# A change to a kernel

A Trainium2 kernel in raw Bass. Each change is traced through the code before it is run; then its result is given, and at the end why.

## The inputs

From the reference program:

~~~python
D_MODEL = 2048
BATCH = 1
SEQ = 512
DEPTH = 1
CHUNK = 64
Q_BLOCK = 128
ROPE_THETA = 10000.0
EPS = 1e-6
MIX_WIDTH = D_MODEL
HEAD_DIM = 128
A_WIDTH = MIX_WIDTH // 2
B_WIDTH = MIX_WIDTH - A_WIDTH
A_HEADS = A_WIDTH // HEAD_DIM
B_HEADS = B_WIDTH // HEAD_DIM
IDX_HEADS = 16
IDX_DIM = 64
TOPK_MAX = 256
SPLITS = (A_WIDTH, A_WIDTH, A_WIDTH, A_WIDTH, IDX_HEADS * IDX_DIM, IDX_DIM, IDX_HEADS,
          B_WIDTH, B_WIDTH, B_WIDTH, B_WIDTH)
N_IN = sum(SPLITS)
DEPTH_2 = 2
SB_HEADS = 8
SB_HEAD_DIM = 128
SB_WIDTH = SB_HEADS * SB_HEAD_DIM
POOL_WINDOWS = (2, 4, 8, 16)
POOL_GROUPS = len(POOL_WINDOWS)
POOL_WIDTH = D_MODEL - SB_WIDTH
POOL_GROUP_DIM = POOL_WIDTH // POOL_GROUPS
MIX_WIDTH_2 = SB_WIDTH + POOL_WIDTH
EVEN_IN = 4 * SB_WIDTH + 2 * POOL_WIDTH
BLOCK_Q = 128
RWKV_HEAD_DIM = 64
RWKV_HEADS = D_MODEL // RWKV_HEAD_DIM
DECAY_LORA = 96
ICLR_LORA = 96
GN_EPS = 64e-5
L2_EPS = 1e-12
LN_EPS = 1e-5
DEEPNORM_ALPHA = (2 * DEPTH_2) ** 0.25
def setup_inputs(seed=0):
    out = dict(first_inputs(seed))
    for name, value in second_inputs(seed + 1).items():
        if name != "x":
            out[name + "_2"] = value
    return out
def setup_inputs(seed=0):
    import zlib
    import numpy as np
    out = dict(_drawn_inputs(seed))
    spreads = {}
    factors = {'ada_b': 4.129,
     'norm_g': 8.0,
     'q_norm_g': 8.0,
     'k_norm_g': 8.0,
     'idx_k_norm_g': 8.0,
     'hgrn_lb_logits': 8.0,
     'hgrn_norm_g': 8.0,
     'ev_pool_scale_2': 4.14,
     'od_w1_2': 8.0,
     'od_w2_2': 8.0,
     'od_a0_2': 8.0,
     'od_k_k_2': 36.091,
     'od_k_a_2': 6.318,
     'od_gn_w_2': 6.85,
     'od_gn_b_2': 25.707}
    for name, (base, spread) in spreads.items():
        noise = np.random.default_rng([zlib.crc32(name.encode()), seed]).standard_normal(out[name].shape)
        drawn = base * np.exp(spread * noise) if base else spread * noise
        out[name] = jnp.asarray(drawn.astype(out[name].dtype))
    for name, factor in factors.items():
        out[name] = (out[name] * factor).astype(out[name].dtype)
    return out
~~~

## The kernel

This version passes the check below. Parts that the changes do not touch are left out, as marked.

~~~python
import math
from contextlib import ExitStack
import numpy as np
import concourse.bass as bass
from concourse import mybir
F32 = mybir.dt.float32
F32R = mybir.dt.float32r
I32 = mybir.dt.int32
ACT = mybir.ActivationFunctionType
ALU = mybir.AluOpType
AX = mybir.AxisListType
P = 128
# ... lines 13 to 24 left out
CH = 64
# ... lines 26 to 80 left out
def wait(eng, sem, value):
    if not isinstance(value, int) or value > 0:
        eng.wait_ge(sem, value)
def tile(buf, i):
    return buf[:, bass.ds(i * SEQ, SEQ)]
def build(nc, xT, positions, cols_d, mats_d, causal_i_d, rows_d, band_d, wpool_d, lora_d, lora1_d, kw_d, ada_d, gate_d, w_d, out):
    ctx = ExitStack()
    with ctx:
# ... lines 89 to 98 left out
        at = (nc.sbuf_base + 31) // 32 * 32
# ... lines 100 to 172 left out
        S = {}
# ... lines 174 to 177 left out
        for name in ("sq", "stat", "sd", "roped", "scores", "masked", "expd", "probs", "pt_t",
# ... lines 179 to 1161 left out
                nc.vector.tensor_tensor(SP_LO, sp, SP_HI.bitcast(F32), ALU.subtract).then_inc(sk("sp"), 1)
# ... lines 1163 to 1310 left out
        def rate_pe(pe, n, k):
# ... lines 1312 to 1317 left out
            for i in (range(2) if k == 1 else range(2, np_) if k == 2 else ()):
                if i == 2:
                    pe.wait_ge(s("prep_act"), pairs[0] + 1)
                for j in range(2):
                    at, to = slice(j * w + i * P, j * w + (i + 1) * P), spare(n)[:, 2 * (i % 2) + j, :]
                    th, tl = (a[:, j * SEQ:(j + 1) * SEQ] for a in (TWA_HI, TWA_LO))
                    nc.tensor.matmul(to, LW_HI(2 * w)[:, at], th, start=True, stop=False)
                    nc.tensor.matmul(to, LW_HI(2 * w)[:, at], tl, start=False, stop=False)
                    m = nc.tensor.matmul(to, LW_LO(2 * w)[:, at], th, start=False, stop=True)
# ... lines 1327 to 1416 left out
            pairs, V, STT = KEY_PAIRS[n], nc.vector.tensor_tensor, nc.vector.scalar_tensor_tensor
            if k == 1:
                for i in range(len(pairs)):
                    dve.wait_ge(s("prep_act"), key_act_done(n, IN_KK, i))
                    V(unit(i, U_SQ), unit(i, U_KK), unit(i, U_KK), ALU.mult).then_inc(s("prep_dve"), 1)
                for i in range(len(pairs)):
                    dve.wait_ge(s("prep_act"), key_act_done(n, IN_HI, i))
                    V(unit(i, U_SQ, True), unit(i, U_SQ), unit(i, U_HI, True).bitcast(F32), ALU.subtract
                      ).then_inc(s("prep_dve"), 1)
            elif k == 2:
                for i in range(len(pairs)):
                    dve.wait_ge(s("prep_act"), key_act_done(n, IN_NORM, i))
                    STT(unit(i, U_KK), unit(i, U_HI), 1.0 / L2_EPS, unit(i, U_KK), ALU.min, ALU.mult)
                for i in range(len(pairs)):
                    dve.wait_ge(s("prep_act"), key_act_done(n, IN_K2, i))
                    V(unit(i, U_SQ), unit(i, U_SQ), unit(i, U_KEY), ALU.mult)
                dve.drain()
                for i, q in enumerate(pairs):
                    V(unit(i, U_A), unit(i, U_A), unit(i, U_KK), ALU.mult)
                    STT(unit(i, U_R), unit(i, U_R), col("r_k", q), unit(i, U_SQ), ALU.mult, ALU.mult
                        ).then_inc(s("prep_dve"), 1)
            elif k == 3:
                for i in range(len(pairs)):
                    dve.wait_ge(s("prep_act"), key_act_done(n, IN_BHI, i))
                    V(unit(i, U_KEY, True), unit(i, U_R), unit(i, U_HI, True).bitcast(F32), ALU.subtract
                      ).then_inc(s("prep_dve"), 1)
        def key_store(pool, n):
            pairs = KEY_PAIRS[n]
            for i, q in enumerate(pairs):
                pool.wait_ge(s("prep_dve"), key_dve_done(n, IN_FACTORS, i))
                for m, u in enumerate((U_KK, U_A, U_SQ)):
                    pool.dma_start(facts_d[m, q], unit(i, u)).then_inc(s("prep_out"), 16)
            for i, q in enumerate(pairs):
                pool.wait_ge(s("prep_act"), key_act_done(n, IN_BONUS, i))
                pool.dma_start(facts_d[3, q], unit(i, U_HI)).then_inc(s("prep_out"), 16)
        def ws(i, n=1):
            buf, first = ((WS, 0) if i < 48 else (X, 48) if i < 64 else (RAW[0], 64) if i < 68 else (GATE[i - 68], i)
                          if i < 70 else (WK, 54))
            return buf[:, (i - first) * SEQ:(i - first + n) * SEQ]
        rows = lambda f: slice(f * CH, (f + 1) * CH)
        bank = lambda i: PJ[:, i, :] if i < 4 else AB[:, i - 4, :]
        banks = lambda i: PJ[:, i:i + 2, :] if i < 4 else AB[:, i - 4:i - 2, :]
        chan = lambda a, h, c: a[rows(h), c * CH:(c + 1) * CH]
        tok = lambda a, r, m, h: a[rows(r), (2 * m + h) * CH:(2 * m + h + 1) * CH]
        def both(i, j, part, at):
            buf, first = (WS, 0) if i < 48 else (X, 48)
            return buf.rearrange("p (u n) -> p u n", n=SEQ)[part, i - first:j - first + 1:j - i, at:at + CH]
        by_parity = lambda a: a.rearrange("p (m r n) -> p r m n", r=2, n=CH)
        by_head = lambda a: a.rearrange("p (m h n) -> p h m n", h=2, n=CH)
        quarter = lambda i, o: banks(i).rearrange("p b (m z) -> p b m z", z=P)[:, :, :, o:o + CH]
        each = lambda name: mat(name)[:, 0:CH].unsqueeze(1).to_broadcast([P, 2 * TB, CH]).rearrange(
            "p (b m) n -> p b m n", b=2)
        def kept(q):
            return 10 * ((q + 2) % 3)
        T_VT, T_DT, T_ET, T_KT, T_R1, T_RD, T_RE, T_RR, T_GS, T_BV = range(10)
        T_K, T_N, T_KE, T_Y, T_F, T_P, T_Q, T_X, T_W, T_N5, T_N6, T_GG, T_S, T_REFF = (
            30, 32, 33, 34, 36, 38, 39, 40, 41, 42, 43, 44, 45, 46)
        T_B, T_EN, T_O2, T_SOLVE, T_EB = 52, 53, 57, 60, 63
        T_BP, T_EBP, T_D, T_E = 68, 68, 69, 70
        AKK = lambda q: ws(54 + q % 2)
        LOGW = lambda q: TBL[:, SEQ:2 * SEQ] if q % 2 else ws(62)
        BONUS = lambda q: ws(71 if q % 2 else 56)
        T_O = lambda t: 58 + (t + 1) % 2
        RR_OF = lambda q: kept(q) + T_RR if q else T_O(1)
        K_OF = lambda q: T_K + q % 2 if q else T_O(0)
        N_OF = lambda q: (T_N if q % 2 else T_N + 15) if q else T_O2
        T_IN = lambda q: 48 if q % 2 == 0 else 64
        T_R, T_V, T_KK, T_K2 = range(4)
        YT = lambda v: ws(T_Y + v % 2)
        DEC = lambda q: SMALL[:, 80 + 8 * (q % 3):88 + 8 * (q % 3)]
        RSET = TBL[:, 0:SEQ]
        SOLVE_IN = [ws(T_SOLVE)[:, b * 256:(b + 1) * 256].rearrange("p (j i) -> p j i", i=BASE16) for b in range(2)]
        SOLVED = ws(T_SOLVE + 1)[:, 0:P].rearrange("p (c i) -> p c i", i=BASE16)
# ... lines 1490 to 1496 stand in the diff
        def token_done(q, i):
            return 4 * q + (1, 2, 3, 4)[i] if q == 0 else 4 * q + (2, 3, 1, 4)[i]
        def token_copied(q, i):
            return (1, 2, 3, 4)[i] if q == 0 else 5 * q + (1, 3, 0, 4)[i]
        def r1_copied(q):
            return min(5 * q + 7, 5 * PAIRS)
        EXP_DECAY, EXP_GROWTH, EXP_BEFORE = range(3)
        def exp_done(q, i):
            return 3 * q + ((1, 2, 3) if q < 2 else (2, 1, 3))[i]
        def early_loaded(q):
            return 64 * (q // 2 + 1)
        def late_loaded(q):
            return 48 if q < 2 else 64 * (q // 2) + 32
        def gate_loaded(q):
            return min(112 + 64 * (q // 2), 512)
        def load_early(eng, q):
            if q >= 2:
                eng.wait_ge(wv(f"in{q % 2}"), early_loaded(q - 2))
                eng.wait_ge(wv("factors"), 3 * (q - 2) + 2)
            for dst, a in ((LOGW(q), rates_d[q, 0]), (AKK(q), facts_d[1, q]), (ws(T_IN(q) + T_R), rkvg_d[0, q]),
                           (ws(T_IN(q) + T_KK), facts_d[0, q])):
                eng.dma_start(dst, a).then_inc(wv(f"in{q % 2}"), 16)
        def load_late(eng, q):
            if q >= 2:
                eng.wait_ge(wv(f"late{q % 2}"), gate_loaded(q - 4) if q >= 4 else late_loaded(q - 2))
                eng.wait_ge(wv("factors"), 3 * (q - 2) + 3)
                eng.wait_ge(wv("bv"), q - 1)
                eng.wait_ge(wv("tok"), token_done(q - 2, 2))
            for dst, a in ((ws(T_IN(q) + T_K2), facts_d[2, q]), (ws(T_IN(q) + T_V), rkvg_d[2, q]), (BONUS(q), facts_d[3, q])):
                eng.dma_start(dst, a).then_inc(wv(f"late{q % 2}"), 16)
        def load_gate(eng, q):
            if q == 4:
                eng.wait_ge(s("rk_stored"), 256)
            eng.wait_ge(wv(f"late{q % 2}"), late_loaded(q + 2) if q + 2 < PAIRS else gate_loaded(q - 2))
            wait(eng, wv("done"), q - 2)
            eng.dma_start(ws(kept(q) + T_GS), rkvg_d[3, q]).then_inc(wv(f"late{q % 2}"), 16)
        def by_row(a, r):
            return a.rearrange("(z y) -> z y", y=8 * DIAG)[:, r * 4 * DIAG:r * 4 * DIAG + CH * CH].rearrange(
                "z (p i) -> p z i", i=CH)
        def by_block(a):
            return a.rearrange("(x y) -> x y", y=DIAG)[:, 0:BASE16 * CH].rearrange("x (j i) -> x j i", i=CH)[
                :, :, 0:BASE16]
        def sp_blocks_out(sp, q):
            sp.wait_ge(wv("nt_sb"), q + 1)
            for r in range(2):
                sp.dma_start(by_row(n_d[q % 2], r), ws(N_OF(q))[rows(r)].rearrange("p (z i) -> p z i", i=CH)
                             ).then_inc(wv("n_out"), 16)
        def sp_blocks_in(sp, q):
# ... lines 1545 to 1558 stand in the diff
                sp.dma_start(by_block(y_d[v % 2])[:, g:BASE16:2, :], SOLVED[rows(g)]).then_inc(wv("y_out"), 16)
        def sp_solved_back(sp, v):
            sp.wait_ge(wv("y_out"), 32 * (v + 1))
            wait(sp, wv("pq"), 2 * (v - 1))
            for r in range(2):
                sp.dma_start(YT(v)[rows(r)].rearrange("p (z i) -> p z i", i=CH), by_row(y_d[v % 2], r)
                             ).then_inc(wv("y_in"), 16)
        def at(p, f, first=0):
# ... lines 1567 to 1577 stand in the diff
            nc.gpsimd.tensor_copy(ws(T_SOLVE + 1)[:, 0:P], mat("solve_init"))
            pool.wait_ge(wv("n_in"), 32 * (v + 1))
            n = SOLVE_IN[v % 2]
            for j in range(BASE16 - 1):
                c, w = j // 2 + 1, BASE16 - 1 - j
                nc.gpsimd.drain()
                P_TT(SCRATCH[:, 0:c, 0:w], n[:, j:j + 1, j + 1:].to_broadcast([P, c, w]),
                     SOLVED[:, 0:c, j:j + 1].to_broadcast([P, c, w]), ALU.mult)
# ... lines 1586 to 1593 stand in the diff
            for m in range(TB):
                i = nc.tensor.transpose(bank(b)[:, m * P:(m + 1) * P], ws(src)[:, m * P:(m + 1) * P], mat("ident"))
            i.then_inc(wv("tok"), 1)
        def pe_token_d(pe, q):
            pe.wait_ge(wv("factors"), 3 * q + 1)
            if q:
                pe.wait_ge(wv("tok_sb"), token_copied(q, 2))
            pe_token(pe, T_D, token_bank(q, 0))
        def pe_token_k(pe, q):
            if q:
                pe.wait_ge(wv("tok_sb"), r1_copied(q - 1))
            pe_token(pe, K_OF(q), 1)
        def pe_token_e(pe, q):
            pe.wait_ge(wv("factors"), 3 * q + 3)
            pe.wait_ge(wv("tok_sb"), token_copied(q, 1 if q else 2))
            pe_token(pe, T_E, 1)
        def pe_token_v(pe, q):
            pe.wait_ge(wv(f"late{q % 2}"), late_loaded(q))
            pe.wait_ge(wv("tok_sb"), token_copied(q - 1, 0) if q else token_copied(0, 1))
            for m in range(TB):
                i = nc.tensor.matmul(bank(token_bank(q, 2))[:, m * P:(m + 1) * P], ws(T_IN(q) + T_V)[:, m * P:(m + 1) * P],
                                     mat("center64"), start=True, stop=True)
            i.then_inc(wv("tok"), 1)
        def pe_pairs(pe, q, lhs, b, done):
            for m in range(TB):
                for r in range(2):
                    for h in range(2):
                        c = 2 * m + r
                        i = nc.tensor.matmul(bank(b + h)[rows(r), m * P:(m + 1) * P], chan(ws(lhs), h, c),
                                             both(RR_OF(q), K_OF(q), rows(h), c * CH), start=True, stop=True)
            i.then_inc(done, 1)
        def pe_nt(pe, q):
            pe.wait_ge(wv("factors"), 3 * q + 2)
            wait(pe, wv("oa_sb"), q - 2)
            pe_pairs(pe, q, T_D, 2, wv("nt"))
        def pe_bt(pe, q):
            pe_pairs(pe, q, T_E, 6, wv("bt"))
        def pe_r1(pe, q):
            pe.wait_ge(wv("masked"), 3 * q + 2)
            for m in range(TB):
                for h in range(2):
                    for r in range(2):
                        i = nc.tensor.matmul(tok(bank(1), r, m, h), tok(ws(T_KE), r, m, h),
                                             tok(ws(kept(q) + T_VT), r, m, h), start=True, stop=True)
            i.then_inc(wv("r1"), 1)
# ... lines 1639 to 1647 stand in the diff
                    for r in range(2):
                        i = nc.tensor.matmul(tok(bank(4), r, m, h), tok(ws(T_N6 if l else T_N5), r, m, h),
                                             tok(ws(T_X), r, m, h), start=True, stop=True)
            i.then_inc(wv("w"), 1)
        def pe_level_y(pe, v, l):
            pe.wait_ge(wv("w_sb"), 2 * v + l + 1)
            for m in range(TB):
                for h in range(2):
                    for r in range(2):
                        i = nc.tensor.matmul(tok(bank(4 if l else 5), r, m, h), tok(ws(T_W), r, m, h),
                                             tok(YT(v), r, m, h), start=True, stop=True)
            i.then_inc(wv("yup"), 1)
        def pe_pq(pe, t, f):
            if f == 0:
                pe.wait_ge(wv("inverse"), 3 * t + 3)
                wait(pe, wv("o"), t)
            for m in (2 * f, 2 * f + 1):
                for h in range(2):
                    for r in range(2):
                        z = (m % 2) * 2 + h
                        i = nc.tensor.matmul(bank(f)[rows(r), z * P:(z + 1) * P], tok(YT(t), r, m, h),
                                             both(kept(t) + T_KT, kept(t) + T_R1, rows(r), (2 * m + h) * CH),
                                             start=True, stop=True)
            i.then_inc(wv("pq"), 1)
        def pe_fg(pe, t):
            pe.wait_ge(wv("pq_sb"), t + 1)
            pe.wait_ge(wv("masked"), 3 * min(t + 2, PAIRS))
            for m in range(TB):
                for h in range(2):
                    for r in range(2):
                        i = nc.tensor.matmul(bank(6 + r)[rows(h), m * P:(m + 1) * P], tok(ws(T_P), r, m, h),
                                             both(kept(t) + T_DT, kept(t) + T_RD, rows(r), (2 * m + h) * CH),
                                             start=True, stop=True)
            i.then_inc(wv("products"), 1)
        def pe_sums(pe, t, b, first, second, done):
            for m in range(TB):
                for h in range(2):
                    o = [bank(b + r)[rows(h), m * CH:(m + 1) * CH] for r in range(2)]
                    for r in range(2):
                        nc.tensor.matmul(o[r], tok(ws(first[0]), r, m, h), tok(ws(first[1]), r, m, h), start=True,
                                         stop=False)
                    for r in range(2):
                        i = nc.tensor.matmul(o[r], tok(ws(second[0]), r, m, h), tok(ws(second[1]), r, m, h),
                                             start=False, stop=True)
            i.then_inc(done, 1)
        def pe_gg(pe, t):
            k = kept(t)
            pe_sums(pe, t, 0, (k + T_ET, k + T_VT), (k + T_DT, T_Q), wv("products"))
        def pe_oa(pe, t):
            pe.wait_ge(wv("pq_sb"), t + 1)
            pe.wait_ge(wv("masked"), 3 * min(t + 2, PAIRS - 1) + 1)
            pe.wait_ge(wv("nt_sb"), min(t + 3, PAIRS))
            k = kept(t)
            pe_sums(pe, t, 2, (k + T_VT, k + T_RE), (T_Q, k + T_RD), wv("oa"))
        def state(c):
            return ws(T_GG)[:, 0:CH] if c == 1 else ws(T_S)[:, c * CH:(c + 1) * CH]
        def pe_hop(pe, t, c):
            if c == 1:
                pe.wait_ge(wv("fgr"), t + 1)
            else:
                pe.wait_ge(wv("st"), 6 * t + c - 1)
            if c < NCH - 1:
                nc.tensor.matmul(bank(6 + c % 2)[:, 0:CH], ws(T_F, 2)[:, c * P:(c + 1) * P], state(c), start=True,
                                 stop=True).then_inc(wv("hop"), 1)
            for h in range(2):
                i = nc.tensor.matmul(chan(bank(0), h, c), state(c)[rows(h), :], chan(ws(T_REFF), h, c), start=True,
                                     stop=True)
            if c == NCH - 1:
                i.then_inc(wv("hop"), 1)
        def pe_ovar(pe, t):
            pe.wait_ge(wv("osq"), t + 1)
            nc.tensor.matmul(bank(4), mat("mean64"), ws(T_O2), start=True, stop=True).then_inc(wv("ovar"), 1)
        def first_pe(pe, k):
            if k == 1:
                pe.wait_ge(evac_a, G_OUT3 - 1)
                pe.wait_ge(evac_d, G_OUT3 - 1)
                pe_token_d(pe, 0)
                pe_nt(pe, 0)
                pe_token_k(pe, 0)
            elif k == 2:
                pe.wait_ge(wv("tok_sb"), token_copied(0, 0))
                pe_token_v(pe, 0)
        def first_between_pe(pe, n):
            if n == 0:
                pe_token_e(pe, 0)
        def wv_pe(pe, t):
            at(t + 1, lambda p: pe_level_w(pe, p, 0))
            at(t, lambda p: pe_hop(pe, p, 5))
            at(t + 2, lambda p: pe_token_e(pe, p), 1)
            at(t, lambda p: pe_hop(pe, p, 6))
            at(t + 1, lambda p: pe_level_y(pe, p, 0))
            at(t, lambda p: pe_hop(pe, p, 7))
            at(t + 3, lambda p: pe_nt(pe, p), 1)
            at(t + 1, lambda p: pe_level_w(pe, p, 1))
            at(t + 2, lambda p: pe_bt(pe, p))
            at(t + 1, lambda p: pe_level_y(pe, p, 1))
            at(t + 3, lambda p: pe_token_v(pe, p), 1)
            for f in range(2):
                at(t + 1, lambda p: pe_pq(pe, p, f))
            if t < PAIRS - 1:
                at(t, lambda p: pe_ovar(pe, p))
            at(t + 1, lambda p: pe_fg(pe, p))
            at(t + 1, lambda p: pe_oa(pe, p))
            at(t + 1, lambda p: pe_gg(pe, p))
            at(t + 3, lambda p: pe_token_d(pe, p), 1)
            at(t + 1, lambda p: pe_hop(pe, p, 1))
            at(t + 2, lambda p: pe_r1(pe, p))
            at(t + 1, lambda p: pe_hop(pe, p, 2))
            at(t + 1, lambda p: pe_hop(pe, p, 3))
            at(t + 3, lambda p: pe_token_k(pe, p), 1)
            at(t + 1, lambda p: pe_hop(pe, p, 4))
        A = nc.scalar.activation
        SIG_SUM = math.exp(-0.5)
        def act_decay(act, q):
            act.wait_ge(wv("sums"), 2 * q + 1)
            A(ws(T_EB), ws(T_B), ACT.Exp, scale=-SIG_SUM).then_inc(wv("exps"), 1)
        def act_decay_before(act, q):
            act.wait_ge(wv("sums"), 2 * q + 2)
            A(ws(T_EBP), ws(T_BP), ACT.Exp, scale=-SIG_SUM).then_inc(wv("exps"), 1)
        def act_growth(act, q):
            act.wait_ge(wv("sums"), 2 * q + 1)
            A(ws(T_EN), ws(T_B), ACT.Exp, scale=SIG_SUM).then_inc(wv("exps"), 1)
        def act_chunk_decay(act, q):
            A(DEC(q), ws(T_B)[:, CH - 1:SEQ:CH], ACT.Exp, scale=-SIG_SUM).then_inc(wv("chunk"), 1)
# ... lines 1772 to 1779 stand in the diff
            act.wait_ge(wv("tok"), token_done(q, i))
            A(ws(kept(q) + dst), bank(b), ACT.Copy).then_inc(wv("tok_sb"), 1)
        def act_r1(act, q):
            act.wait_ge(wv("r1"), q + 1)
            A(ws(kept(q) + T_R1), bank(1), ACT.Copy, scale=-1.0).then_inc(wv("tok_sb"), 1)
        def act_level(act, v, l):
            act.wait_ge(wv("w"), 2 * v + l + 1)
            A(ws(T_W), bank(4), ACT.Copy).then_inc(wv("w_sb"), 1)
        def act_pq(act, t):
            act.wait_ge(wv("pq"), 2 * t + 2)
            for f in range(2):
                m = A(WS.rearrange("p (u n) -> p u n", n=SEQ)[:, T_P:T_Q + 1, f * 256:(f + 1) * 256].rearrange(
                    "p u (z n) -> p u z n", n=CH),
                      bank(f).rearrange("p (z u n) -> p u z n", u=2, n=CH), ACT.Copy)
            m.then_inc(wv("pq_sb"), 1)
        def act_oa(act, t):
            act.wait_ge(wv("oa"), t + 1)
            wait(act, wv("done"), t - 1)
            A(by_parity(ws(T_O(t))), banks(2)[:, :, 0:SEQ // 2].rearrange("p b (m n) -> p b m n", n=CH),
              ACT.Copy).then_inc(wv("oa_sb"), 1)
        def act_out_square(act, t):
            act.wait_ge(wv("o"), t + 1)
            A(ws(T_O2), ws(T_O(t)), ACT.Square).then_inc(wv("osq"), 1)
        def act_out_norm(act, t):
            act.wait_ge(wv("ovar"), t + 1)
            A(ws(T_O2), bank(4), ACT.Ln, bias=SC[:, 2:3])
        def act_out_exp(act, t):
            act.drain()
            A(ws(T_O2), ws(T_O2), ACT.Exp, scale=-0.5).then_inc(wv("ors"), 1)
        def first_act(act, k):
            if k == 1:
                act_decay(act, 0)
                act_growth(act, 0)
                act_decay_before(act, 0)
                act_chunk_decay(act, 0)
            elif k == 2:
                act_token(act, 0, 0)
                act_nt(act, 0)
                act_token(act, 0, 1)
                act_token(act, 0, 2)
                act_token(act, 0, 3)
                act_decay(act, 1)
        def wv_act(act, t):
            at(t + 1, lambda p: act_level(act, p, 0))
            at(t + 2, lambda p: act_token(act, p, 3), 1)
            at(t + 3, lambda p: act_nt(act, p), 1)
            at(t, lambda p: act_out_square(act, p))
            at(t + 1, lambda p: act_level(act, p, 1))
            at(t + 3, lambda p: act_chunk_decay(act, p), 1)
            at(t + 5, lambda p: load_early(act, p), 2)
            at(t + 3, lambda p: act_token(act, p, 2), 1)
            at(t + 1, lambda p: act_pq(act, p))
            at(t + 4, lambda p: act_growth(act, p), 1)
            at(t + 4, lambda p: act_decay(act, p), 2)
            at(t + 4, lambda p: act_decay_before(act, p), 1)
            at(t, lambda p: act_out_norm(act, p))
            at(t, lambda p: act_out_exp(act, p))
            at(t + 1, lambda p: act_oa(act, p))
            at(t + 3, lambda p: act_token(act, p, 0), 1)
            at(t + 4, lambda p: load_late(act, p), 2)
            at(t + 1, lambda p: load_gate(act, p))
            at(t + 2, lambda p: act_r1(act, p))
            at(t + 3, lambda p: act_token(act, p, 1), 1)
        V, STT = nc.vector.tensor_tensor, nc.vector.scalar_tensor_tensor
        src = lambda q, m: ws(T_IN(q) + m)
        def dve_sums(dve, q):
            dve.wait_ge(wv(f"in{q % 2}"), early_loaded(q))
            wait(dve, wv("chunk"), q)
            nc.vector.tensor_tensor_scan(ws(T_B), RSET, LOGW(q), 0.0, ALU.mult, ALU.add).then_inc(wv("sums"), 1)
        def dve_sums_before(dve, q):
            dve.drain()
            V(ws(T_BP), ws(T_B), LOGW(q), ALU.subtract).then_inc(wv("sums"), 1)
# ... lines 1852 to 1854 left out
        def dve_d(dve, q):
            dve.wait_ge(wv("exps"), exp_done(q, EXP_GROWTH))
            if q:
                dve.wait_ge(wv("nt"), q)
                dve.wait_ge(wv("tok"), token_done(q - 1, 0))
            V(ws(T_D), AKK(q), ws(T_EN), ALU.mult).then_inc(wv("factors"), 1)
        def dve_k(dve, q):
            dve.wait_ge(wv("exps"), exp_done(q, EXP_BEFORE))
            wait(dve, wv("bt"), q - 1)
            V(ws(K_OF(q)), src(q, T_KK), ws(T_EBP), ALU.mult).then_inc(wv("factors"), 1)
        def dve_e(dve, q):
            dve.wait_ge(wv(f"late{q % 2}"), late_loaded(q))
            wait(dve, wv("bt"), q)
            V(ws(T_E), src(q, T_K2), ws(T_EN), ALU.mult).then_inc(wv("factors"), 1)
        def dve_rd(dve, q):
            dve.wait_ge(wv("nt_sb"), q + 1)
            V(by_head(ws(kept(q) + T_RD)), quarter(2, 0), each("incl_each"), ALU.mult).then_inc(wv("masked"), 1)
        def dve_ke(dve, q):
            dve.wait_ge(wv("bt"), q + 1)
            V(by_head(ws(T_KE)), quarter(6, CH), each("strict_each"), ALU.mult).then_inc(wv("masked"), 1)
        def dve_re(dve, q):
            V(by_head(ws(kept(q) + T_RE)), quarter(6, 0), each("incl_each"), ALU.mult).then_inc(wv("masked"), 1)
        def dve_bv(dve, q):
            V(ws(kept(q) + T_BV), BONUS(q), src(q, T_V), ALU.mult).then_inc(wv("bv"), 1)
# ... lines 1879 to 1889 left out
        def dve_factors(dve, t):
            if t == 0:
                dve.wait_ge(wv("y_zero"), 2)
# ... lines 1893 to 1966 left out
            at(t + 1, lambda p: dve_hop(dve, p, 3))
            at(t + 2, lambda p: dve_inverse(dve, p))
            at(t + 1, lambda p: dve_hop(dve, p, 4))
            at(t + 4, lambda p: dve_k(dve, p), 1)
        s("reset_in")
        s("out_stored")
        @block.sync
        def _(sp):
            sp.dma_start(COL[:, :], cols_d).then_inc(cols_in, 16)
            for k in range(SLOTS):
                sp.dma_start(WK[:, k * 4 * SEQ:(k + 1) * 4 * SEQ], ada_d[0, k]).then_inc(ada_in[k], 16)
            sp.dma_start(MAT[:, :], mats_d).then_inc(consts_in, 16)
            sp.dma_start(CI[:, :], causal_i_d).then_inc(consts_in, 16)
            sp.dma_start(MASK.bitcast(I32)[:, 0:SEQ], positions).then_inc(consts_in, 16)
            for q in range(4):
                sp.dma_start(X[:, q * 4 * SEQ:(q + 1) * 4 * SEQ].rearrange("p (k n) -> p k n", n=SEQ),
                             xT.rearrange("(k p) n -> p k n", p=P)[:, q * 4:(q + 1) * 4, :]).then_inc(x_in, 16)
            with sp.Fori(1, ADA_GROUPS) as cg:
                for k in range(SLOTS):
                    sp.wait_ge(ada_used, SLOTS * (cg - 1) + (k + 1))
                    sp.wait_ge(ada_added, SLOTS * (cg - 1) + (k + 1))
                    sp.dma_start(WK[:, k * 4 * SEQ:(k + 1) * 4 * SEQ],
                                 ada_d[bass.ds(cg, 1), k, :, :].rearrange("a p n -> (a p) n")
                                 ).then_inc(ada_in[k], 16)
            def key_load(j):
                at = KEY_AT + j
                sp.wait_ge(wl_ready, at - 1)
                sp.dma_start(key_raw(j), kw_d[j]).then_inc(raw_in[at % 2], 16)
            def w_load_first(k):
                wait(sp, wl_ready, slot(0, k) - 1)
                sp.dma_start(RAW[k % 2][:, :], w_d[0, k]).then_inc(raw_in[k % 2], 16)
            def w_load_lora(G):
                for k in range(SLOTS):
                    sp.wait_ge(wl_ready, slot(G, k) - 1)
                    sp.dma_start(narrow(RAW[k % 2], 4 * LORA)[:, :, 0:2 * LORA],
                                 lora1_d[k].rearrange("p (j n) -> p j n", j=SKT)).then_inc(raw_in[k % 2], 16)
            def w_load(G, first=G_QI):
                for k in range(SLOTS):
                    sp.wait_ge(wl_ready, slot(G, k) - 1)
                    sp.dma_start(RAW[k % 2][:, :], w_d[bass.ds(G - first, 1), k, :, :].rearrange("a p n -> (a p) n")
                                 ).then_inc(raw_in[k % 2], 16)
            for k in range(KEY_AT):
                w_load_first(k)
            for j in range(KEY_SLOTS):
                key_load(j)
            w_load_first(KEY_AT)
            with sp.Fori(1, G_LORA) as G:
                w_load(G)
            w_load_lora(G_LORA)
            for n in range(15):
                w_load(G_RW + n, G_QI + 1)
            def w_load_g(k):
                sp.wait_ge(wl_ready, slot(G_OUT3 - 1, k) - 1)
                sp.dma_start(RAW[k % 2][:, :], w_d[G_OUT3 - G_QI - 2, k]).then_inc(raw_in[k % 2], 16)
            for k in range(2):
                w_load_g(k)
            sp.wait_ge(s("rk_stored"), 16 * 13)
            sp.wait_ge(s("res_stored"), 128)
            sp.wait_ge(slot_done, done(G_RW + 12))
            sp.wait_ge(s("prep_out"), RATES_OUT + 64 * KEY_PAIRS[14][0])
            load_early(sp, 0)
            load_late(sp, 0)
            for k in range(2, SLOTS):
                w_load_g(k)
            sp.wait_ge(wl_ready, done(G_OUT3 - 1) - 1)
            sp.wait_ge(s("prep_out"), RATES_OUT + 64 * PAIRS)
            load_early(sp, 1)
            load_late(sp, 1)
            sp_blocks_out(sp, 0)
            sp_blocks_in(sp, 0)
            sp.wait_ge(wv("y_zero"), 1)
            for v in range(2):
# ... lines 2039 to 2045 stand in the diff
            for t in range(-2, PAIRS):
                wv_sp(sp, t)
            sp.wait_ge(wv("factors"), 3 * PAIRS)
            sp.wait_ge(wv("bv"), PAIRS)
            sp.wait_ge(wv("tok"), token_done(PAIRS - 1, 2))
            def w_load_last(k):
                wait(sp, wl_ready, slot(G_OUT3, k) - 1)
                sp.dma_start(RAW[k % 2][:, :], w_d[G_OUT3 - G_QI - 1, k]).then_inc(raw_in[k % 2], 16)
            for k in range(SLOTS):
                w_load_last(k)
            sp.wait_ge(wv("done"), PAIRS)
            for g in range(4):
                sp.dma_start(blocks4(X[:, 4 * g * SEQ:4 * (g + 1) * SEQ]), x1_d[4 * g:4 * g + 4].rearrange(
                    "k p n -> p k n")).then_inc(x_back, 16)
            with sp.Fori(G_OUT3 + 1, GROUPS) as G:
                w_load(G, G_QI + 1)
            for kt in range(KT):
                sp.wait_ge(s("ln_out"), KT + kt + 1)
                sp.dma_start(out[kt], tile(X, kt)).then_inc(s("out_stored"), 16)
            sp.wait_ge(s("out_stored"), 16 * KT)
        @block.gpsimd
        def _(pool):
            pool.wait_ge(consts_in, 48)
            for i, name in enumerate(("mean64", "swap64", "ident")):
                for half in range(2):
                    nc.gpsimd.tensor_copy(MATK[:, i * P + half * IDX_DIM:i * P + (half + 1) * IDX_DIM],
                                          mat(name)[:, 0:IDX_DIM])
            pool.drain().then_inc(angles, 1)
            pool.wait_ge(ix("roped"), 4)
            pool.dma_start(RESET, rows_d[:, 0:SEQ]).then_inc(side_in[0], 16)
            pool.wait_ge(side_in[0], 16)
            pool.wait_ge(ix("acc"), 2 * LOGIT_PAIRS)
            for k in range(2):
                gate_load(pool, 0, k)
            with pool.Fori(0, HEADS) as n:
                gate_pool(pool, n, behind=hg("scaled"))
            with pool.Fori(HEADS, KT - 1) as n:
                gate_pool(pool, n)
            gate_pool(pool, KT - 1, last=True)
            pool.wait_ge(s("mix_done"), 2 * HEADS)
            pool.dma_start(BAND, band_d).then_inc(side_in[1], 16)
            for g in range(4):
                wait(pool, s("res_added"), g)
                src = xT.rearrange("(k p) n -> p k n", p=P)
                pool.dma_start(blocks4(wk(0, 4)), src[:, 4 * g:4 * g + 4, :]).then_inc(s("res_in"), 16)
                pool.wait_ge(s("res_added"), g + 1)
                pool.dma_start(x1_d[4 * g:4 * g + 4].rearrange("k p n -> p k n"),
                               blocks4(X[:, 4 * g * SEQ:4 * (g + 1) * SEQ])).then_inc(s("res_stored"), 16)
            for g in range(4):
                pool.wait_ge(s("mix_done"), PBASE if g == 0 else PBASE + g)
                pool.dma_start(WP, wpool_d[g]).then_inc(pk("w_in"), 16)
            pool.wait_ge(s("mix_done"), PBASE + 4)
            pool.wait_ge(s("res_stored"), 64)
            for g in range(4):
                wait(pool, s("res_added"), 4 + g)
                pool.dma_start(blocks4(wk(0, 4)), x1_d[4 * g:4 * g + 4].rearrange("k p n -> p k n")
                               ).then_inc(s("res_in"), 16)
            pool.wait_ge(s("ln_out"), KT)
            for g in range(4):
                pool.dma_start(x1_d[4 * g:4 * g + 4].rearrange("k p n -> p k n"),
                               blocks4(X[:, 4 * g * SEQ:4 * (g + 1) * SEQ])).then_inc(s("res_stored"), 16)
            pool.dma_start(RSET, rows_d[:, 0:SEQ]).then_inc(s("reset_in"), 16)
            for n in range(16):
                m, g = n // 4, n % 4
                if n == 15:
                    pool.wait_ge(wl_ready, done(G_OUT3 - 1) - 1)
                    pool.wait_ge(slot_done, done(G_OUT3 - 1) - 1)
                    nc.gpsimd.memset(YT(0), 0.0)
# ... lines 2114 to 2119 stand in the diff
                    key_store(pool, n)
                pool.wait_ge(evac_a, G_RW + n + 1)
                pool.wait_ge(evac_d, G_RW + n + 1)
                pool.dma_start(rkvg_d[m, 4 * g:4 * g + 4].rearrange("k p n -> p k n"),
                               blocks4(wk(0, 4))).then_inc(s("rk_stored"), 16)
            pool.wait_ge(wl_ready, done(G_OUT3 - 1))
            pool.wait_ge(slot_done, done(G_OUT3 - 1))
            nc.gpsimd.memset(ws(T_F, 2), 0.0)
            nc.gpsimd.drain().then_inc(wv("y_zero"), 1)
            for t in range(1, PAIRS):
                wv_pool(pool, t)
        @block.tensor
        def _(pe):
            pe.wait_ge(silu_c, 1)
            pe.wait_ge(ones_set, 1)
            for cg in range(ADA_GROUPS):
                if cg == 1:
                    pe.wait_ge(consts_in, 48)
                ada_pe(pe, cg, cg % 2)
            ada_columns(pe, ADA_GROUPS - 1, 1)
            pe_slot(pe, G_QI, 0, refill=0, parts=True)
            for k in range(1, KEY_AT):
                pe_slot(pe, G_QI, k, refill=0)
            for j in range(KEY_SLOTS):
                pe_key_slot(pe, j)
            def key_each_pe(k, i):
                if i == 3:
                    kw_stat_pe(pe)
                elif i == 14:
                    kw_swap_pe(pe)
            pe_slot(pe, G_QI, KEY_AT, each=key_each_pe)
            pe_group(pe, G_QI + 1, each=qi_each_pe(pe, 0))
            pe_group(pe, G_HG, each=qi_each_pe(pe, 1))
            with pe.Fori(1, HEADS) as h:
                pe_group(pe, G_HG + h, steps=lambda k: hg_pe(pe, h - 1, k),
                         between=lambda n, m: n == 1 and hg_pe(pe, h - 1, "out"))
            pe_group(pe, G_ATT, steps=lambda k: hg_pe(pe, HEADS - 1, k),
                     between=lambda n, m: n == 1 and hg_pe(pe, HEADS - 1, "out"))
            with pe.Fori(1, HEADS) as h:
                pe_group(pe, G_ATT + h, steps=lambda k: att_pe(pe, h - 1, k),
                         between=lambda n, m: n == 2 and att_pe(pe, h - 1, "probs"))
            def last_pool_between(n):
                if n == 0:
                    pool_pe(pe, 3, 0)
                elif n == 2:
                    pool_pe(pe, 3, 1)
            def pe_out2_first():
                wait(pe, evac_a, G_OUT2)
                wait(pe, evac_d, G_OUT2)
                for k in range(SLOTS - 1):
                    pe.wait_ge(xl_ready, KT * 3 + SKT * (k + 1))
                    pe_slot(pe, G_OUT2, k, between=(lambda n, m: last_pool_between(n)) if k == 0 else None)
                    if k == 1:
                        pool_pe(pe, 3, 3)
                pe_slot(pe, G_OUT2, SLOTS - 1, refill=3)
            def pe_out3_first():
                for k in range(SLOTS):
                    pe_slot(pe, G_OUT3, k, refill=9, row=(lambda j: j == 0 and pe_ovar(pe, PAIRS - 1)) if k == 0 else None)
            def pe_out_ln(G0, l):
                if l == 0:
                    pe_out2_first()
                else:
                    pe_out3_first()
                for g in range(1, 4):
                    pe_group(pe, G0 + g, bank=(PJ, AB)[g % 2], ago=1,
                             steps=lambda k: ln_mean_pe(pe, l, g, k),
                             between=(lambda n, m: ln_between_pe(pe, l, n, m)) if g == 3 else None,
                             each=(lambda k, i: ln_each_pe(pe, l, k, i)) if g == 3 else None)
                ln_last_pe(pe, l)
            def last_head_pe(k, n):
                if n == 1 and k % 2 == 0:
                    att_pe(pe, HEADS - 1, k)
            def last_head_row_pe(j):
# ... lines 2193 to 2663 left out
    w_in, ev, at = np.asarray(w_in)[0], np.asarray(ev_w_in_2)[0], 0
# ... lines 2665 to 2719 left out
~~~

## The check

Each version is built for the chip and then run in the instruction-level simulator with its race detector on. The run must end, and the outputs must be finite and agree with the reference within bounds. A version can fail by a data race, a semaphore race, a deadlock, NaN or inf, wrong values, a read of memory that it has not written, or a refusal by the build. The simulator fills memory that was never written with NaN and refuses most reads of bytes that still belong to an earlier tile.

## Change 1, to the kernel above

~~~diff
--- before.py
+++ after.py
@@ -1490,7 +1490,7 @@
         SCRATCH = ws(T_SOLVE + 1)[:, P:2 * P].rearrange("p (c i) -> p c i", i=BASE16)
         wv = lambda n: s("wv_" + n)
         for name in ("in0", "in1", "chunk", "sums", "exps", "factors", "tok", "tok_sb",
-                     "nt", "nt_sb", "bt", "masked", "r1", "bv", "n_out", "n_in", "levels", "levels6", "solved", "y_zero", "late0", "late1",
+                     "nt", "nt_sb", "bt", "masked", "r1", "bv", "n_out", "n_in", "levels", "solved", "y_zero", "late0", "late1",
                      "y_out", "y_in", "w", "w_sb", "yup", "inverse", "pq", "pq_sb", "products", "oa", "oa_sb", "fgr",
                      "hop", "st", "o", "osq", "ovar", "ors", "done"):
             wv(name)
@@ -1545,14 +1545,6 @@
             sp.wait_ge(wv("n_out"), 32 * (q + 1))
             for g in range(2):
                 sp.dma_start(SOLVE_IN[q % 2][rows(g)], by_block(n_d[q % 2])).then_inc(wv("n_in"), 16)
-        def sp_levels(sp, q):
-            wait(sp, wv("w"), 2 * q)
-            for l, w in ((5, 16), (6, 32)):
-                for b in range(P // (2 * w)):
-                    at, to = b * 2 * w, (b * 2 * w) % CH + w
-                    view = lambda i: ws(i)[at:at + w, :].rearrange("p (z i) -> p z i", i=CH)[:, :, to:to + w]
-                    sp.dma_start(view(T_N5 if l == 5 else T_N6), view(N_OF(q))
-                                 ).then_inc(wv("levels" if l == 5 else "levels6"), 16)
         def sp_solved_out(sp, v):
             sp.wait_ge(wv("solved"), v + 1)
             for g in range(2):
@@ -1567,11 +1559,10 @@
             if first <= p < PAIRS:
                 f(p)
         def wv_sp(sp, t):
+            at(t + 2, lambda q: sp_solved_out(sp, q), 1)
+            at(t + 2, lambda q: sp_solved_back(sp, q), 1)
             at(t + 3, lambda q: sp_blocks_out(sp, q), 1)
-            at(t + 2, lambda q: sp_solved_out(sp, q), 1)
             at(t + 3, lambda q: sp_blocks_in(sp, q), 1)
-            at(t + 2, lambda q: sp_solved_back(sp, q), 1)
-            at(t + 2, lambda q: sp_levels(sp, q), 1)
         def pool_solve(pool, v):
             P_TT = nc.gpsimd.tensor_tensor
             wait(pool, wv("y_out"), 32 * v)
@@ -1586,8 +1577,20 @@
                 nc.gpsimd.drain()
                 m = P_TT(SOLVED[:, 0:c, j + 1:], SOLVED[:, 0:c, j + 1:], SCRATCH[:, 0:c, 0:w], ALU.subtract)
             m.then_inc(wv("solved"), 1)
+        def pool_levels(pool, q):
+            pool.wait_ge(wv("nt_sb"), q + 1)
+            wait(pool, wv("w"), 2 * q)
+            nc.gpsimd.drain()
+            for l, w in ((5, 16), (6, 32)):
+                for b in range(P // (2 * w)):
+                    at, to = b * 2 * w, (b * 2 * w) % CH + w
+                    view = lambda i: ws(i)[at:at + w, :].rearrange("p (z i) -> p z i", i=CH)[:, :, to:to + w]
+                    nc.gpsimd.tensor_copy(view(T_N5 if l == 5 else T_N6), view(N_OF(q)))
+                    m = nc.gpsimd.drain()
+                m.then_inc(wv("levels"), 1)
         def wv_pool(pool, t):
             at(t, lambda q: pool_solve(pool, q))
+            at(t, lambda q: pool_levels(pool, q))
         def token_bank(q, i):
             return 1 if i % 2 or not (q or i == 0) else 5 if q else 0
         def pe_token(pe, src, b):
@@ -1639,9 +1642,9 @@
         def pe_level_w(pe, v, l):
             pe.wait_ge(wv("inverse"), 3 * v + l + 1)
             if l:
-                pe.wait_ge(wv("levels6"), 32 * (v + 1))
+                pe.wait_ge(wv("levels"), 2 * v + 2)
             else:
-                pe.wait_ge(wv("levels"), 64 * (v + 1))
+                pe.wait_ge(wv("levels"), 2 * v + 1)
                 wait(pe, wv("ors"), v - 1)
             for m in range(TB):
                 for h in range(2):
@@ -1772,8 +1775,7 @@
         def act_nt(act, q):
             act.wait_ge(wv("nt"), q + 1)
             if q > 1:
-                act.wait_ge(wv("levels"), 64 * (q - 1))
-                act.wait_ge(wv("levels6"), 32 * (q - 1))
+                act.wait_ge(wv("levels"), 2 * (q - 1))
             A(by_head(ws(N_OF(q))), quarter(2, CH), ACT.Copy).then_inc(wv("nt_sb"), 1)
         def act_token(act, q, i):
             dst, b = (T_DT, T_KT, T_VT, T_ET)[i], token_bank(q, i)
@@ -2039,7 +2041,6 @@
                 for r in range(2):
                     sp.dma_start(by_row(y_d[v], r), YT(0)[rows(r)].rearrange("p (z i) -> p z i", i=CH)
                                  ).then_inc(s("prep_in"), 16)
-            sp_levels(sp, 0)
             sp.wait_ge(s("prep_in"), RATES_IN + 48 * PAIRS + 64)
             sp_solved_out(sp, 0)
             sp_solved_back(sp, 0)
@@ -2114,6 +2115,7 @@
                     nc.gpsimd.memset(ws(T_N5, 2), 0.0)
                     nc.gpsimd.drain().then_inc(wv("y_zero"), 1)
                     pool_solve(pool, 0)
+                    pool_levels(pool, 0)
                 if n in RATE_PAIRS:
                     rate_store(pool, n)
                 elif n in KEY_PAIRS:
~~~

### Trace

1. The diff in order, without judgement.
 - Semaphore list: `levels6` goes, `levels` stays.
 - `sp_levels` goes: DMAs from `N_OF(q)` into `T_N5` and `T_N6`, +16 each.
 - `wv_sp`: for one t, the order was blocks_out(t+3), solved_out(t+2), blocks_in(t+3), solved_back(t+2), levels(t+2). It becomes solved_out(t+2), solved_back(t+2), blocks_out(t+3), blocks_in(t+3).
 - `pool_levels` is new: six GpSimd copies, each followed by a drain, with `levels` +1 per level. `wv_pool` calls it after `pool_solve`.
 - `pe_level_w` waits for `levels` 2v+1 or 2v+2.
 - `act_nt` waits for `levels` 2(q-1).
 - The SP prologue loses `sp_levels(sp, 0)`; the Pool prologue gains `pool_levels(pool, 0)`.

2. Operands of the new copies.
 - For w=16, b=0..3, the rows are 0..15, 32..47, 64..79 and 96..111, at columns 16 or 48 onward of each 64.
 - For w=32, b=0,1, the rows are 0..31 and 64..95, at column 32.
 - Source and destination share partitions, both are in SBUF, and steps after dim 0 stay in one row. Are starts at partitions 32, 64 and 96 allowed on GpSimd? The Trainium skill gives a start rule of 0/32/64/96 for TensorE tile positions and says that core k serves 16 partitions from 16k. It does not say whether a GpSimd operand may start at 32, 64 or 96. A refusal is a possible risk that the skill does not decide.

3. Are the sources written and the destinations free?
 - `pool_levels` waits `nt_sb >= q+1`, which ACT raises on the copy into `N_OF(q)`. For q=0 that is unit 57, for q=1 unit 32, for q=2 unit 47.
 - `T_N5`, `T_N6` (42, 43) were zeroed by `memset(ws(T_N5, 2), 0.0)` and drained in the prologue.
 - Before overwriting them, Pool waits `w >= 2q`, so both W products of pair q-1 are complete. This closes for q=0, a middle q and the last.

4. `levels` counts. The drain after the last copy of l=5 makes the count 2q+1, the one after l=6 makes it 2q+2. PE waits for 1 and 2 at v=0, and 7 and 8 at v=3. `act_nt(2)` waits for 2, so `N_OF(0)` is released; `act_nt(3)` waits for 4, which frees unit 32 after pair 1. Pool is the only visible source, and its increments sit on drains. Closed.

5. Deadlock?
 - `pool_solve(v)` follows `pool_levels(v-1)`, which needs W of pair v-2. That needs `inverse` and `levels` of v-2, both earlier work.
 - `sp_solved_back(v)` needs `pq >= 2(v-1)`, the products of pair v-2.
 - At t=-1, solved_out(1) needs `solved >= 2`, hence `n_in >= 64`, supplied by blocks_in(1) at t=-2.
 - No cycle appears among the printed lines.

6. SP reordering, DRAM and SOLVE_IN.
 - `blocks_in(q)` overwrites `SOLVE_IN[q % 2]`, last read by `pool_solve(q-2)`. SP passed `solved >= q` in solved_out(q-1) just before, so that read is over. It also proves `n_in` of pair q-1 complete before pair q adds to it.
 - `solved_out(v)` overwrites `y_d[v % 2]`, read by solved_back(v-2). `solved(v)` follows `pool_levels(v-1)`, which waits for W of v-2, and `pe_level_w(v-2, 0)` waits for `inverse`. The body of `dve_inverse`, where `y_in` should be waited for, is left out.
 - `YT(v)` is overwritten after `pq >= 2(v-1)`, so the PE product reads of pair v-2 are over.

7. SP reordering and the `y_in` count. Each `sp_solved_back` starts two DMAs, each `.then_inc(wv("y_in"), 16)`. Is batch v-1 complete when batch v starts? It must be, for otherwise a wait for 32v can be filled by parts of batch v. The Trainium skill warns that two in-flight DMAs sharing a semaphore can satisfy the earlier count before the earlier data lands, and that completion is not FIFO per issuing engine.

8. The old order for v=1. Before solved_back(1), SP ran blocks_out(2), which waits `nt_sb >= 3`. ACT raises that in `act_nt(2)` at t=-1, after `act_level(0, 0)` in its program. That waits `w >= 1`, PE waits `inverse >= 1`, and the inverse of pair 0 needs its `y_in` data. Batch 0 was therefore done. At v=3 the same route is nt(4), act_level(2,0), inverse(2), batch 2. The old blocks_out placed before solved_back carried this order.

9. The new order for v=1. Before solved_back(1), SP has passed blocks_out(1) (`nt_sb >= 2`), `n_out`, `solved >= 2`, `y_out >= 64`; `wait(sp, wv("pq"), 0)` does nothing.
 - `act_nt(1)` is in wv_act(-2), where `act_level(-1)` does not exist.
 - `pool_solve(1)` waits `y_out >= 32`, the outbound batch. `pool_levels(0)` waits only `nt_sb >= 1`, with a zero `w` wait.
 - None of these visible waits is on `y_in` itself.

10. Does a later pair restore it? For v=3, `pq >= 4` proves pair 1. `solved >= 4` leads through `pool_levels(2)`, which waits `w >= 4`: pair 1 again. `n_in >= 128` leads to `nt_sb >= 4` and `act_nt(3)` at t=0, after `act_level(1, 0)`: pair 1. On DVE, `dve_k(3)` is at t=-1, behind `dve_inverse(1)`. Each path traced here stops at v-2. By these paths alone batch 2 and batch 3 could be in flight together. The last v behaves likewise by these paths.

11. Correction to step 8's scope: the exact `y_in` wait and the DVE prologue are in left-out lines. An unseen DVE dependency could add order at v=1; for v=3 the printed ACT, PE, Pool and DVE placement gives none, and the printed part of DVE puts `dve_inverse(2)` after `dve_k(3)`.

12. Remaining place: removing `levels6` needs all its users gone. The printed ones, in `act_nt` and `pe_level_w`, are changed. `T_O2` as `N_OF(0)` is rewritten only after `o`, which follows the products of pair 0 and thus both levels.

13. Weighing. The copies' data and counts are ordered. The strongest printed doubt is on `y_in`: of the paths traced, moving blocks_out(t+3) behind solved_back(t+2) removes the only visible wait that implied the previous `y_in` batch, so the wait for that batch may be met by the next batch's increments. Second is a possible refusal of the starts in step 2, which would come first if it exists but is not established. The forecast is a semaphore race on `wv_y_in`.

Verdict before the run: it fails with a semaphore race (chance of passing: 27 in 100).

### Result

The version passed the check. It also gave the right result on a Trainium2 chip.

## Why change 1 passed

A near version failed with a data race:

~~~text
RaceCondition: Serialization hazard (Pool instruction with Q7 core 2 reading SBUF partitions 32-47 then Pool instruction with Q7 core 0 reading SBUF partitions 32-47): the earlier instruction is Pool instruction #345 and engine Pool is only synchronized with Pool instructions through #344 when the current instruction issues; two Q7 cores both reading, or both writing, the same 16 SBUF partitions at the same time can corrupt data and hang the Pool engine (seen on trn2 hardware). Make the Pool engine wait for the earlier instruction's completion before it issues the current one.
Earlier instruction:
[cut]
~~~

From that version to this one:

~~~diff
--- before.py
+++ after.py
@@ -1581,9 +1581,11 @@
             pool.wait_ge(wv("nt_sb"), q + 1)
             wait(pool, wv("w"), 2 * q)
+            nc.gpsimd.drain()
             for l, w in ((5, 16), (6, 32)):
                 for b in range(P // (2 * w)):
                     at, to = b * 2 * w, (b * 2 * w) % CH + w
                     view = lambda i: ws(i)[at:at + w, :].rearrange("p (z i) -> p z i", i=CH)[:, :, to:to + w]
-                    m = nc.gpsimd.tensor_copy(view(T_N5 if l == 5 else T_N6), view(N_OF(q)))
+                    nc.gpsimd.tensor_copy(view(T_N5 if l == 5 else T_N6), view(N_OF(q)))
+                    m = nc.gpsimd.drain()
                 m.then_inc(wv("levels"), 1)
         def wv_pool(pool, t):
~~~

The riskiest part is `pool_levels`, where Pool copies start at partitions 0, 32, 64 and 96 (w=16) and 0 and 64 (w=32), while `pool_solve` uses operands starting at 0. By the settled counting, core 0 serves 32-47 in the w=16, b=1 copy, and core 2 serves them in a full-partition instruction.

The near version lacked the `nc.gpsimd.drain()` before the loops. Its message names core 2, then core 0, both reading 32-47. No six-copy instruction uses core 2, so #345 is likely the last `ALU.subtract` of `pool_solve` and the later one the w=16, b=1 copy. The message does not identify the later instruction. The w=16, b=0 copy (core 0 on 0-15, core 0 before too) is not exposed, which fits that it was not named.

The leading drain closes that pair. `m = nc.gpsimd.drain()` after each copy closes the others: the copies that start at 32, 64 and 96 before the next full-partition instruction, such as those of the next `pool_solve`. Which of these drains is needed alone was not run. The deciding rule comes from the message. Because `then_inc` sits on a drain, `levels` also reports finished copies, a use of drain that the Trainium skill's PSUM page supports.

The trace in hindsight. Step 13 turned "the only visible wait" into a forecast. The paths traced in steps 9 and 10 reach only pair v-2; SP's own waits for `n_out` and `y_out`, on DMAs that it issued after the earlier batch, were not followed. But step 7's "It must be" assumed how the `y_in` wait is written and that the checker objects, and step 11 had already noted that the wait is not printed. The pass shows that no such race was reported; what explains it was not traced.

The place no step visited is the cores of neighbouring Pool instructions. Step 2 listed the start partitions and cited "core k serves 16 partitions from 16k" but asked only about legality; counting from the operand start would have shown the changing owner. Step 3 closed on `nt_sb` and `w`, never testing the drains between `pool_solve` and the copies. Step 2's possible refusal did not occur.

To carry over. When GpSimd copies with differing start partitions are added beside full-partition Pool work, count the cores from each operand's start and look for a drain between any two instructions in which different cores read or write the same 16 partitions.
